# A change to a kernel

A Trainium2 kernel in raw Bass. Each change is traced through the code before it is run; then its result is given, and at the end why.

## The inputs

From the reference program:

~~~python
D_MODEL = 1024
BATCH = 1
SEQ = 256
DEPTH = 1
CHUNK = 64
LEFT_CHUNKS = 8
BAND = LEFT_CHUNKS + 1
ATTN_HEADS = 8
HEAD_DIM = 64
ATTN_WIDTH = ATTN_HEADS * HEAD_DIM
REL_MAX = 256
REL_SIZE = (CHUNK - 1) + REL_MAX + 1
SSM_WIDTH = D_MODEL // 2
SSM_GROUP = 16
SSM_GROUPS = SSM_WIDTH // SSM_GROUP
SSM_STATE = 64
DT_MIN = 0.001
DT_MAX = 0.1
N_BRANCHES = 2
IN_WIDTH = 3 * ATTN_WIDTH + SSM_WIDTH + N_BRANCHES * D_MODEL
N_EXPERTS = 32
TOP_K = 4
D_EXPERT = D_MODEL
SWIGLU_LIMIT = 7.0
SWIGLU_ALPHA = 1.702
EXPERT_BLOCK = 256
LN_EPS = 1e-5
DEEPNORM_ALPHA = (2 * DEPTH) ** 0.25
DEEPNORM_BETA = (8 * DEPTH) ** -0.25
NEG_INF = -1e30
kernel_name = "streaming_hybrid_relattn_s5_moe"
~~~

The reference program's inputs, by name, type and shape:

~~~text
x: float32 [1, 256, 1024]
ln_in_g: float32 [1024]
ln_in_b: float32 [1024]
w_in: float32 [1, 1024, 4096]
b_gate: float32 [1, 2048]
rel_bias: float32 [1, 8, 320]
lam_re: float32 [1, 32, 64]
lam_im: float32 [1, 32, 64]
log_dt: float32 [1, 32]
ssm_b_re: float32 [1, 32, 64, 16]
ssm_b_im: float32 [1, 32, 64, 16]
ssm_c_re: float32 [1, 32, 16, 64]
ssm_c_im: float32 [1, 32, 16, 64]
ssm_d: float32 [1, 512]
w_glu: float32 [1, 512, 1024]
w_up_attn: float32 [1, 512, 1024]
w_up_ssm: float32 [1, 512, 1024]
w_o: float32 [1, 1024, 1024]
ln1_g: float32 [1, 1024]
ln1_b: float32 [1, 1024]
router_w: float32 [1, 1024, 32]
router_b: float32 [1, 32]
w_gate_up: float32 [1, 32, 1024, 2048]
b_gate_up: float32 [1, 32, 2048]
w_down: float32 [1, 32, 1024, 1024]
b_down: float32 [1, 32, 1024]
ln2_g: float32 [1, 1024]
ln2_b: float32 [1, 1024]
~~~

## The kernel

This version passes the check below. Parts that the changes do not touch are left out, as marked.

~~~python
from contextlib import ExitStack
import numpy as np
import concourse.bass as bass
from concourse import mybir
F32 = mybir.dt.float32
I32 = mybir.dt.int32
U32 = mybir.dt.uint32
ALU = mybir.AluOpType
ACT = mybir.ActivationFunctionType
AX_X = mybir.AxisListType.X
P = 128
T = 256
TT = T // P
D = 1024
KD = D // P
AW = 512
KA = AW // P
HEADS, HD = 8, 64
CHUNK = 64
REL = 320
GS = 16
NST = 64
ST = 16
E = 32
TOPK = 4
CAP = 64
ROUNDS = T // CAP
PAIRS = E // 2
LIMIT = 7.0
SWALPHA = 1.702
EPS = 1e-5
ALPHA = 2.0 ** 0.25
MAGIC = 12582912.0
TWO_PI = 6.2831845
INV_2PI = float(1.0 / (2.0 * np.pi))
GELU_A, GELU_C = 0.044715, 0.7978845608028654
FAR = 1000.0
K_ORDER = [2, 3, 4, 5, 6, 7, 1, 0]
J_ORDER = [1, 0, 2, 3]
C_G, C_B, C_GATE, C_D, C_RE, C_IM, C_DT, C_END = 0, 8, 16, 32, 36, 52, 68, 84
O_ID, O_UP, O_SLOT, O_TIME, O_MASK, O_ALPHA, O_END = 0, 128, 256, 384, 640, 642, 770
def trunk_and_moe(nc, x, w_in, w_glu, w_ua, w_us, w_o, w_gu, w_dn, rel_bias, router_w, router_b,
                  cols_d, bc_d, consts_d, lnrows_d, bgu_d, bdn_d, out):
    with ExitStack() as ctx:
        def sb(name, shape, dt=F32):
            return ctx.enter_context(nc.sbuf_tensor(name, shape, dt))
        def sem(name):
            return ctx.enter_context(nc.semaphore(name))
# ... lines 49 to 54 left out
        BT = g1[:, 8192:9216].rearrange("p (r b m s) -> p r b m s", r=2, b=4, m=2)
# ... lines 56 to 62 left out
        QT = dn[:, 0:1024].rearrange("p (j t) -> p j t", j=KA)
        KT = dn[:, 2048:3072].rearrange("p (j t) -> p j t", j=KA)
        PT0 = dn[:, 0:2048].rearrange("p (h t) -> p h t", h=HEADS)
        PT1 = dn[:, 2048:3072].rearrange("p (h t) -> p h t", h=HEADS)
        V = dn[:, 3072:4096].rearrange("p (a n) -> p a n", a=TT)
        relb = dn[:, 4096:6144].rearrange("p (h j) -> p h j", h=HEADS)
        CT = dn[:, 6144:7168].rearrange("p (r i c) -> p r i c", r=2, i=ST)
# ... lines 70 to 74 left out
        XT = hT_mem[:, 0:1024].rearrange("p (k c) -> p k c", k=KD)
# ... lines 76 to 96 left out
        PG = mid[:, 1280:1536].rearrange("p (a s) -> p a s", a=TT)
# ... lines 98 to 111 left out
        posx = sb("posx", [P, TT, ROUNDS * E + 2])
        gx = sb("gx", [P, TT, ROUNDS * E])
# ... lines 114 to 116 left out
        mv = sb("mv", [P, TT, 2])
        rstd = sb("rstd", [P, TT])
# ... lines 119 to 121 left out
        logits = sb("logits", [P, TT, E])
        top = sb("top", [P, TT, 8])
        topi = sb("topi", [P, TT, 8], U32)
        topf = sb("topf", [P, TT, 8])
        ex = sb("ex", [P, TT, 8])
        mask = sb("mask", [P, TT, E])
        rwb = sb("rwb", [P, E])
        cmax = sb("cmax", [P, 1])
        cint = sb("cint", [P, 1], I32)
        rw = posx[:, :, :].rearrange("p a e -> p (a e)")[:, 0:KD * E].rearrange("p (k e) -> p k e", k=KD)
        oneh = attnT_m[:, 256:512].rearrange("p (a k e) -> p a k e", a=TT, k=TOPK)
        oneg = attnT_m[:, 512:768].rearrange("p (a k e) -> p a k e", a=TT, k=TOPK)
        GdT = attnT_m[:, 768:1024]
        ones = sb("ones", [P, P])
        ps = [ctx.enter_context(nc.psum_tensor(f"ps{i}", [P, 512], F32)) for i in range(8)]
        psA, psB, psY, psM = ps[4], ps[5], ps[6], ps[7]
        x_in = [sem(f"x_in{i}") for i in range(TT)]
        const_in, cols_in, bc_in, relb_in, rb_in = (sem(n) for n in ("const_in", "cols_in", "bc_in", "relb_in", "rb_in"))
        rw_in, lnin_in, ln1_in, bgu_in, bdn_in, ln2_in = (sem(n) for n in ("rw_in", "lnin_in", "ln1_in", "bgu_in", "bdn_in", "ln2_in"))
        w_loaded = [sem(f"w_loaded{s}") for s in range(4)]
        gu_loaded = [[sem(f"gu_loaded{a}_{k}") for k in range(KD)] for a in range(2)]
        dn_loaded = [sem(f"dn_loaded{j}") for j in range(4)]
        vec_chain, act_chain, pool_chain = sem("vec_chain"), sem("act_chain"), sem("pool_chain")
        xhat_ready, hT_psum, hT_act, hT_vec = sem("xhat_ready"), sem("hT_psum"), sem("hT_act"), sem("hT_vec")
        dt_ready, lam_ready, decay_ready, turn_ready, sin_ready, coef_ready = (
            sem(n) for n in ("dt_ready", "lam_ready", "decay_ready", "turn_ready", "sin_ready", "coef_ready"))
        ang_ready, table_ready = sem("ang_ready"), sem("table_ready")
        bt_ready, ct_ready, h_ready = sem("bt_ready"), sem("ct_ready"), sem("h_ready")
        proj_done, proj_act, proj_vec = sem("proj_done"), sem("proj_act"), sem("proj_vec")
# ... lines 151 to 157 left out
        logit_psum, top_ready, topexp, mask_ready, pos_psum, gd_ready, gdT_psum, gdT_ready = (
            sem(n) for n in ("logit_psum", "top_ready", "topexp", "mask_ready", "pos_psum", "gd_ready", "gdT_psum", "gdT_ready"))
        count_psum = sem("count_psum")
        gd_zero, bdn_zero = sem("gd_zero"), sem("bdn_zero")
        gdT_used, var_ready, rstd_ready = sem("gdT_used"), sem("var_ready"), sem("rstd_ready")
        slots_ready, count_ready, pad_ready = sem("slots_ready"), sem("count_ready"), sem("pad_ready")
        gtz_zero = sem("gtz_zero")
        p_ready, gather_psum, xt_ready = sem("p_ready"), sem("gather_psum"), sem("xt_ready")
        sel_ready, gu_done, gu_used, dn_used = sem("sel_ready"), sem("gu_done"), sem("gu_used"), sem("dn_used")
# ... lines 167 to 170 left out
        G_U, G_Q, G_K, G_V, G_GATE, G_US, G_UA, G_END = 0, 4, 8, 12, 16, 32, 40, 48
        B_GLU, B_US, B_UA, B_WO = 8, 9, 10, 11
        used_up = [(proj_done, g) for g in (4, 8, 12, 16, 20, 24, 28, 32)] + [(glu_psum, 4)]
        def h_half(tt, i):
            return h[:, tt, i * 512:(i + 1) * 512]
        def w_in_block(c0):
            return w_in[:, c0:c0 + 512].rearrange("(k p) n -> p k n", p=P)
# ... lines 178 to 180 left out
        def bank_of(g):
            return ps[g % 2][:, 0:T]
        def read_by_act(g):
            return g < G_US
        def group_read(g):
            mine = [i for i in range(g + 1) if read_by_act(i) == read_by_act(g)]
            return (proj_act if read_by_act(g) else proj_vec), len(mine)
        def gu_src(e, k):
            return w_gu[e, k * P:(k + 1) * P, :]
        def dn_src(e, j):
            return w_dn[e, 2 * j * P:2 * (j + 1) * P, :].rearrange("(k p) n -> p k n", p=P)
        block = ctx.enter_context(nc.Block())
        @block.sync
        def _(sp):
            def load_block(i):
                if i >= 4:
                    sp.wait_ge(*used_up[i - 4])
                src = blocks[i]
                nk = src.shape[1]
                dst = stream[i % 4].rearrange("p (k n) -> p k n", k=nk)
                for a in range(2):
                    ks = slice(a * nk // 2, (a + 1) * nk // 2)
                    sp.dma_start(dst[:, ks, :], src[:, ks, :]).then_inc(w_loaded[i % 4], 16)
            for tt in range(TT):
                sp.dma_start(h[:, tt, :], x[tt * P:(tt + 1) * P, :]).then_inc(x_in[tt], 16)
            load_block(0)
            sp.dma_start(bc_raw, bc_d).then_inc(bc_in, 16)
            for i in range(1, 4):
                load_block(i)
            for a in range(2):
                sp.dma_start(relb[CHUNK * a:CHUNK * a + CHUNK, :, :],
                             bass.AP(tensor=rel_bias.tensor, offset=0, ap=[[1, CHUNK], [REL, HEADS], [1, 256]])).then_inc(relb_in, 16)
            for i in range(4, len(blocks)):
                load_block(i)
            def load_gu(e, a, k):
                sp.dma_start(gu_ring[:, a, k, :], gu_src(e, k)).then_inc(gu_loaded[a][k], 16)
            def load_dn(e, j):
                sp.dma_start(dn_ring[:, 2 * j:2 * j + 2, :], dn_src(e, j)).then_inc(dn_loaded[j], 16)
# ... lines 219 to 228 left out
            load_gu(1, 1, 1)
            sp.wait_ge(proj_done, G_UA)
            load_gu(0, 0, 2)
            load_gu(0, 0, 3)
            sp.wait_ge(proj_done, G_END)
            load_gu(0, 0, 4)
            load_gu(0, 0, 5)
            sp.wait_ge(mix_ready, KD)
            load_gu(1, 1, 6)
            load_gu(1, 1, 7)
            sp.wait_ge(wo_done, 3)
            load_gu(0, 0, 6)
            load_gu(0, 0, 7)
            sp.wait_ge(wo_done, 4)
            load_gu(0, 0, 1)
            load_gu(0, 0, 0)
            def gu_loads(n, e, a):
                for i, k in enumerate(K_ORDER):
                    if i % 2 == 0:
                        sp.wait_ge(gu_used, n * KD + (i + 2 - 2 * KD))
                    sp.dma_start(gu_ring[:, a, k, :],
                                 w_gu[bass.ds(e, 1), k * P:(k + 1) * P, :].rearrange("o p n -> (o p) n")).then_inc(gu_loaded[a][k], 16)
            def dn_loads(n, e):
                for i, j in enumerate(J_ORDER):
                    if i % 2 == 0:
                        sp.wait_ge(dn_used, n * 4 + (i + 2 - 4))
                    sp.dma_start(dn_ring[:, 2 * j:2 * j + 2, :],
                                 w_dn[bass.ds(e, 1), 2 * j * P:2 * (j + 1) * P, :].rearrange("o (k p) n -> p (o k) n", p=P)).then_inc(dn_loaded[j], 16)
            swap = PAIRS - 3
            with sp.Fori(1, swap) as it:
                gu_loads(it * 2, it * 2, 0)
                dn_loads(it * 2 - 1, it * 2 - 1)
                gu_loads(it * 2 + 1, it * 2 + 1, 1)
                dn_loads(it * 2, it * 2)
            gu_loads(2 * swap, 2 * swap, 0)
            dn_loads(2 * swap - 1, 2 * swap - 1)
            dn_loads(2 * swap, 2 * swap)
            gu_loads(2 * swap + 1, 2 * swap + 1, 1)
            dn_loads(2 * swap + 1, 2 * swap + 1)
            with sp.Fori(swap + 1, PAIRS) as it:
                for a in range(2):
                    gu_loads(it * 2 + a, it * 2 + a, a)
                    dn_loads(it * 2 + a, it * 2 + a)
            sp.wait_ge(count_ready, 1)
# ... lines 273 to 282 left out
            for tt in range(TT):
                for i in range(2):
                    sp.wait_ge(out_ready, 2 * tt + i + 1)
                    sp.dma_start(out[tt * P:(tt + 1) * P, i * 512:(i + 1) * 512], h_half(tt, i)).then_inc(out_done, 16)
            sp.wait_ge(out_done, 2 * 16 * TT)
        @block.scalar
        def _(act):
            chain = [0]
            def link(ins):
                chain[0] += 1
                ins.then_inc(act_chain, 1)
                act.wait_ge(act_chain, chain[0])
            act.dma_start(cols[:, :], cols_d).then_inc(cols_in, 16)
            act.dma_start(consts[:, :], consts_d).then_inc(const_in, 16)
            act.dma_start(rwb[:, :], router_b.to_broadcast([P, E])).then_inc(rb_in, 16)
            act.dma_start(rw, router_w.rearrange("(k p) e -> p k e", p=P)).then_inc(rw_in, 16)
            act.wait_ge(cols_in, 16)
            act.activation(lamw[:, 0, :], cols[:, C_DT:C_DT + ST], ACT.Exp).then_inc(dt_ready, 1)
            act.wait_ge(lam_ready, 1)
            act.activation(decay[:, :], lamw[:, 1, :], ACT.Exp).then_inc(decay_ready, 1)
            def tables(b):
                act.wait_ge(ang_ready, b + 1)
                link(act.activation(cosT[:, b], sinT[:, b], ACT.Sin, scale=TWO_PI / 2))
                link(act.activation(sinT[:, b], sinT[:, b], ACT.Sin, scale=TWO_PI))
                link(act.activation(cosT[:, b], cosT[:, b], ACT.Square))
                act.activation(cosT[:, b], cosT[:, b], ACT.Copy, scale=-2.0, bias=1.0).then_inc(table_ready, 1)
# ... lines 309 to 359 left out
            for i in (1, 3, 5):
                act.wait_ge(pt_psum, i + 1)
                dst = (PT0[:, 2 * i:2 * i + 2, :] if i < 4 else PT1[:, 4 * (i - 4):4 * (i - 4) + 4, :])
                act.activation(dst.rearrange("p h t -> p (h t)"), ps[2 + i][:, :], ACT.Copy).then_inc(pt_act, 1)
            for tt in range(TT):
                act.wait_ge(h1T_psum, 2 * tt + 2)
                act.activation(h1T[:, 4:8, tt * P:(tt + 1) * P], ps[2 * tt + 1][:, :].rearrange("p (k t) -> p k t", k=4), ACT.Copy).then_inc(h1T_act, 1)
                act.wait_ge(top_ready, tt + 1)
                act.activation(ex[:, tt, 0:TOPK], top[:, tt, 0:TOPK], ACT.Exp, bias=topf[:, tt, 7:8],
                               accum_out=ex[:, tt, 4:5]).then_inc(topexp, 1)
            for i, bank in ((0, psM), (1, psA)):
                act.wait_ge(gather_psum, i + 1)
                act.activation(XT[:, 4 * i:4 * i + 4, :].rearrange("p k c -> p (k c)"), bank[:, :], ACT.Copy).then_inc(xt_ready, 1)
            act.wait_ge(gdT_psum, TT)
            act.activation(GdT, psY[:, 0:256], ACT.Copy).then_inc(gdT_ready, 1)
            def pair_work(it):
                for a in range(2):
                    n = it * 2 + a
                    act.wait_ge(xg_ready, n + 1)
                    act.activation(sig, xg, ACT.Sigmoid, scale=SWALPHA).then_inc(sig_ready, 1)
                    if a == 1:
                        act.wait_ge(gather_psum, it * 2 + 3)
                        act.activation(XT[:, 0:4, :].rearrange("p k c -> p (k c)"), psM[:, :], ACT.Copy).then_inc(xt_ready, 1)
                    act.wait_ge(gt_psum, n + 2)
                    act.activation(GTz[0:64, a, 0, :], psY[0:64, 0:256], ACT.Copy).then_inc(gt_ready, 1)
# ... lines 385 to 387 left out
                    if a == 1:
                        act.wait_ge(gather_psum, it * 2 + 4)
                        act.activation(XT[:, 4:8, :].rearrange("p k c -> p (k c)"), psA[:, :], ACT.Copy).then_inc(xt_ready, 1)
            with act.Fori(0, PAIRS) as it:
                pair_work(it)
# ... lines 393 to 401 left out
        def _(pool):
            chain = [0]
            def link(ins):
                chain[0] += 1
                ins.then_inc(pool_chain, 1)
                pool.wait_ge(pool_chain, chain[0])
            norms = [0]
            def inverse_deviation(tt):
                norms[0] += 1
                pool.wait_ge(var_ready, norms[0])
                pool.tensor_tensor(rstd[:, tt:tt + 1], mv[:, tt, 1:2], half_power[:, :], ALU.pow).then_inc(rstd_ready, 1)
            pool.memset(ones[:, :], 1.0).then_inc(pad_ready, 1)
            link(pool.memset(CT, 0.0))
# ... lines 415 to 446 left out
            link(pool.tensor_tensor(h[:, :, :], h[:, :, :], rows[:, 0, :].unsqueeze(1).to_broadcast([P, TT, D]), ALU.mult))
            pool.tensor_tensor(h[:, :, :], h[:, :, :], rows[:, 1, :].unsqueeze(1).to_broadcast([P, TT, D]), ALU.add).then_inc(h_ready, 1)
            for tt in range(TT):
                inverse_deviation(tt)
            pool.wait_ge(ln1_done, 2 * TT)
            pool.wait_ge(logit_psum, TT)
            pool.memset(Gd, 0.0).then_inc(gd_zero, 1)
            pool.dma_start(bgu, bgu_d).then_inc(bgu_in, 16)
            def pair_work(it, pair):
                for a in range(2):
                    n, e = it * 2 + a, pair * 2 + a
                    pool.wait_ge(gu_done, n + 1)
                    picked = ident.rearrange("p (q e) -> p q e", q=4)[:, :, bass.ds(e, 1)].to_broadcast([P, 4, CAP])
                    pool.tensor_tensor(sel4[a], picked, ones[:, 0:CAP].unsqueeze(1).to_broadcast([P, 4, CAP]), ALU.mult).then_inc(sel_ready, 1)
# ... lines 461 to 482 left out
        def _(dve):
            chain = [0]
            def link(ins):
                chain[0] += 1
                ins.then_inc(vec_chain, 1)
                dve.wait_ge(vec_chain, chain[0])
            norms = [0]
            def half_stats(tt, i, v):
                chain[0] += 1
                dve.bn_stats(stat[:, tt, i, :], v).then_inc(vec_chain, 1)
            def norm_rows(tt, signal, halves, gain=None, shift=None):
                dve.wait_ge(vec_chain, chain[0])
                norms[0] += 1
                link(dve.bn_aggr(mv[:, tt, :], stat[:, tt, :, :].rearrange("p a b -> p (a b)")))
                dve.tensor_scalar(mv[:, tt, 1:2], mv[:, tt, 1:2], EPS, None, ALU.add).then_inc(var_ready, 1)
                if gain is not None:
                    for i in range(2):
                        chain[0] += 1
                        dve.scalar_tensor_tensor(out=h_half(tt, i), in0=halves[i], scalar=mv[:, tt, 0:1], in1=gain[:, i * 512:(i + 1) * 512],
                                                 op0=ALU.subtract, op1=ALU.mult).then_inc(vec_chain, 1)
                    dve.wait_ge(vec_chain, chain[0])
                dve.wait_ge(rstd_ready, norms[0])
                for i in range(2):
                    if gain is None:
                        dve.tensor_scalar(h_half(tt, i), halves[i], mv[:, tt, 0:1], rstd[:, tt:tt + 1], ALU.subtract, ALU.mult).then_inc(signal, 1)
                    else:
                        dve.scalar_tensor_tensor(out=h_half(tt, i), in0=h_half(tt, i), scalar=rstd[:, tt:tt + 1], in1=shift[:, i * 512:(i + 1) * 512],
                                                 op0=ALU.mult, op1=ALU.add).then_inc(signal, 1)
            for tt in range(TT):
                dve.wait_ge(x_in[tt], 16)
                for i in range(2):
                    half_stats(tt, i, h_half(tt, i))
                norm_rows(tt, xhat_ready, [h_half(tt, i) for i in range(2)])
            L = lambda i: lamw[:, i, :]
            lre, lim = cols[:, C_RE:C_RE + ST], cols[:, C_IM:C_IM + ST]
            dve.wait_ge(cols_in, 16)
            dve.wait_ge(dt_ready, 1)
            dve.tensor_tensor(L(1), lre, L(0), ALU.mult).then_inc(lam_ready, 1)
            link(dve.tensor_tensor(L(2), lim, L(0), ALU.mult))
            link(dve.tensor_scalar(L(3), L(2), INV_2PI, None, ALU.mult))
            link(dve.tensor_scalar(L(4), L(3), MAGIC, -MAGIC, ALU.add, ALU.add))
            dve.tensor_tensor(turn[:, :], L(3), L(4), ALU.subtract).then_inc(turn_ready, 1)
            dve.wait_ge(turn_ready, 1)
            for k in (2, 3, 6, 7):
                dve.wait_ge(hT_psum, k // 2 + 1)
                dve.tensor_scalar(hT[:, k, :], ps[4 + k // 2][:, (k % 2) * T:(k % 2) * T + T], cols[:, C_G + k:C_G + k + 1],
                                  cols[:, C_B + k:C_B + k + 1], ALU.mult, ALU.add).then_inc(hT_vec, 1)
            def phases(b):
                ang = sinT[:, b]
                if b == 0:
                    dve.wait_ge(const_in, 16)
                link(dve.tensor_tensor(ang, times.unsqueeze(1).to_broadcast([P, 4, T]),
                                       turn[:, 4 * b:4 * b + 4].unsqueeze(2).to_broadcast([P, 4, T]), ALU.mult))
                link(dve.tensor_scalar(tmp, ang, MAGIC, -MAGIC, ALU.add, ALU.add))
                dve.tensor_tensor(ang, ang, tmp, ALU.subtract).then_inc(ang_ready, 1)
                dve.wait_ge(ang_ready, b + 1)
            phases(0)
# ... lines 540 to 559 left out
            def ssm_block(b):
# ... lines 561 to 563 left out
                for j in range(2):
# ... lines 565 to 570 left out
                    chain[0] += 2
                    dve.tensor_tensor(z_re[:, v], z_re[:, v], tmp_both[:, :, 1], ALU.add).then_inc(vec_chain, 1)
                    dve.tensor_tensor(z_im[:, v], z_im[:, v], tmp_both[:, :, 0], ALU.subtract).then_inc(vec_chain, 1)
                    dve.wait_ge(vec_chain, chain[0])
                for zz in (z_re, z_im):
                    for i in range(4):
                        n = 4 * b + i
                        dve.tensor_tensor_scan(zz[:, i], decay[:, n:n + 1].to_broadcast([P, T]), zz[:, i], 0.0,
                                               ALU.mult, ALU.add).then_inc(vec_chain, 1)
                        chain[0] += 1
                dve.wait_ge(vec_chain, chain[0])
                if b >= 1:
                    dve.wait_ge(y_psum, b)
                chain[0] += 2
                dve.tensor_tensor(s_re, z_re, cs, ALU.mult).then_inc(vec_chain, 1)
                dve.tensor_tensor(tmp, z_im, sn, ALU.mult).then_inc(vec_chain, 1)
                dve.wait_ge(vec_chain, chain[0])
                link(dve.tensor_tensor(s_re, s_re, tmp, ALU.subtract))
                chain[0] += 2
                dve.tensor_tensor(s_im, z_re, sn, ALU.mult).then_inc(vec_chain, 1)
                dve.tensor_tensor(tmp, z_im, cs, ALU.mult).then_inc(vec_chain, 1)
                dve.wait_ge(vec_chain, chain[0])
                dve.tensor_tensor(s_im, s_im, tmp, ALU.add).then_inc(s_ready, 1)
                dve.wait_ge(s_ready, b + 1)
            def y_block(b):
                dve.wait_ge(y_psum, b + 1)
                dve.scalar_tensor_tensor(out=uT[:, b, :], in0=uT[:, b, :], scalar=cols[:, C_D + b:C_D + b + 1],
                                         in1=ps[6 + b // 2][:, (b % 2) * 256:(b % 2) * 256 + 256], op0=ALU.mult, op1=ALU.add).then_inc(y_used, 1)
            ssm_block(0)
            phases(2)
# ... lines 601 to 615 left out
            for a, Sx in ((1, S1), (0, S0)):
                for c in range(2):
# ... lines 618 to 620 left out
                    for half in range(2 * (a + 1)):
                        dve.wait_ge(score_psum, half // 2 + 1 if a else 3)
                        hs = 2 if a else 4
                        hh = slice(4 * (half // 2) + half % 2, 4 * (half // 2) + half % 2 + 2 * hs - 1, 2)
                        src = ps[2 + half] if a else ps[6 + half]
                        src = src[q, :].rearrange("p (h k) -> p h k", h=hs)[:, :, 0:nk]
                        dve.tensor_tensor(Sx[q, hh, 0:nk], src, relb[q, hh, rev], ALU.add).then_inc(score_used, 1)
            dve.wait_ge(score_used, 12)
            for a, Sx in ((0, S0), (1, S1)):
                link(dve.tensor_reduce(negmax[:, a, :], Sx, AX_X, ALU.max))
            dve.tensor_scalar(negmax[:, :, :], negmax[:, :, :], -1.0, None, ALU.mult).then_inc(max_ready, 1)
            dve.wait_ge(gelu_sig, 1)
            dve.tensor_tensor(uT, uT, gel, ALU.mult).then_inc(gelu_ready, 1)
            def normalize(a, Sx):
                dve.tensor_tensor(Sx, Sx, psums[:, a, :].unsqueeze(2).to_broadcast([P, HEADS, P * (a + 1)]), ALU.mult).then_inc(p_norm, 1)
# ... lines 636 to 643 left out
            normalize(1, S1)
            dve.wait_ge(proj_act, G_US)
            def gated_ssm(n):
                dve.wait_ge(proj_done, G_US + n + 1)
                dve.tensor_tensor(mixT[:, n, :], bank_of(G_US + n), gatesT[:, 8 + n, :], ALU.mult).then_inc(proj_vec, 1)
            for n in range(4):
                gated_ssm(n)
            for i in (0, 2, 4):
                dve.wait_ge(pt_psum, i + 1)
                dst = (PT0[:, 2 * i:2 * i + 2, :] if i < 4 else PT1[:, 4 * (i - 4):4 * (i - 4) + 4, :])
                dve.tensor_copy(dst.rearrange("p h t -> p (h t)"), ps[2 + i][:, :]).then_inc(pt_vec, 1)
            gated_ssm(4)
            gated_ssm(5)
# ... lines 657 to 661 left out
            for n in range(8):
                dve.wait_ge(proj_done, G_UA + n + 1)
                if n >= 2:
                    dve.wait_ge(mix_ready, n - 1)
                dve.tensor_tensor(gel[:, n % 2, :], bank_of(G_UA + n), gatesT[:, n, :], ALU.mult).then_inc(proj_vec, 1)
                dve.wait_ge(proj_vec, 8 + n + 1)
                dve.tensor_tensor(mixT[:, n, :], mixT[:, n, :], gel[:, n % 2, :], ALU.add).then_inc(mix_ready, 1)
            dve.wait_ge(h_ready, 1)
            dve.wait_ge(ln1_in, 32)
            def residual(tt, i):
                dve.wait_ge(wo_done, 2 * tt + i + 1)
                link(dve.scalar_tensor_tensor(out=h_half(tt, i), in0=h_half(tt, i), scalar=ALPHA, in1=ps[4 + 2 * tt + i][:, :],
                                              op0=ALU.mult, op1=ALU.add))
                half_stats(tt, i, h_half(tt, i))
            def new_h(tt):
                norm_rows(tt, ln1_done, [h_half(tt, i) for i in range(2)], rows[:, 0, :], rows[:, 1, :])
                dve.wait_ge(ln1_done, 2 * tt + 2)
                dve.wait_ge(h1T_psum, 2 * tt + 1)
                dve.tensor_copy(h1T[:, 0:4, tt * P:(tt + 1) * P], ps[2 * tt][:, :].rearrange("p (k t) -> p k t", k=4)).then_inc(h1T_vec, 1)
            iota_e = times[:, 0:E].unsqueeze(1).to_broadcast([P, TOPK, E])
            def choose(a):
                dve.wait_ge(logit_psum, a + 1)
                link(dve.tensor_tensor(logits[:, a, :], ps[4 + a][:, 0:E], rwb[:, :], ALU.add))
                link(dve.max(top[:, a, :], logits[:, a, :]))
                link(dve.max_index(topi[:, a, :], top[:, a, :], logits[:, a, :]))
                chain[0] += 1
                dve.tensor_copy(topf[:, a, 0:7], topi[:, a, 0:7]).then_inc(vec_chain, 1)
                dve.tensor_scalar(topf[:, a, 7:8], top[:, a, 0:1], -1.0, None, ALU.mult).then_inc(top_ready, 1)
                dve.wait_ge(vec_chain, chain[0])
                link(dve.tensor_tensor(oneh[:, a], iota_e, topf[:, a, 0:TOPK].unsqueeze(2).to_broadcast([P, TOPK, E]), ALU.is_equal))
                dve.tensor_reduce(mask[:, a, :], oneh[:, a].rearrange("p k e -> p e k"), AX_X, ALU.add).then_inc(mask_ready, 1)
            def gates(a):
                dve.wait_ge(topexp, a + 1)
                link(dve.reciprocal(ex[:, a, 5:6], ex[:, a, 4:5]))
                link(dve.tensor_scalar(ex[:, a, 0:TOPK], ex[:, a, 0:TOPK], ex[:, a, 5:6], None, ALU.mult))
                link(dve.tensor_tensor(oneg[:, a], oneh[:, a], ex[:, a, 0:TOPK].unsqueeze(2).to_broadcast([P, TOPK, E]), ALU.mult))
            def first_slots(tt):
                dve.wait_ge(mask_ready, tt + 1)
                dve.wait_ge(pos_psum, tt + 1)
                link(dve.scalar_tensor_tensor(out=logits[:, tt, :], in0=mask[:, tt, :], scalar=FAR,
                                              in1=ps[6][:, tt * E:(tt + 1) * E], op0=ALU.mult, op1=ALU.add))
                link(dve.tensor_scalar(posx[:, tt, 0:E], logits[:, tt, :], -FAR, None, ALU.add))
                for a in range(2):
                    dve.tensor_scalar(Pm[:, tt, CAP * a:CAP * a + CAP], slots[:, 0:CAP], posx[:, tt, a:a + 1], None, ALU.is_equal).then_inc(p_ready, 1)
            residual(0, 0)
            residual(0, 1)
            new_h(0)
            residual(1, 0)
            dve.wait_ge(rb_in, 16)
            choose(0)
            residual(1, 1)
            new_h(1)
            gates(0)
            dve.wait_ge(logit_psum, TT)
            first_slots(0)
            choose(1)
            first_slots(1)
            dve.wait_ge(count_psum, 1)
            link(dve.tensor_reduce(cmax[:, :], ps[5][:, 2 * E:3 * E], AX_X, ALU.max))
            dve.tensor_copy(cint[:, :], cmax[:, :]).then_inc(count_ready, 1)
            gates(1)
            dve.wait_ge(gd_zero, 1)
            for a in range(TT):
                dve.tensor_reduce(Gd[:, a, 0:E], oneg[:, a].rearrange("p k e -> p e k"), AX_X, ALU.add).then_inc(gd_ready, 1)
            def next_rows(it_next):
                for tt in range(TT):
                    for a in range(2):
                        where = posx[:, tt, bass.ds(it_next * 2 + a, 1)]
                        dve.tensor_scalar(Pm[:, tt, CAP * a:CAP * a + CAP], slots[:, 0:CAP], where, None, ALU.is_equal).then_inc(p_ready, 1)
            for r in range(1, ROUNDS):
                dve.tensor_scalar(posx[:, :, r * E:(r + 1) * E], logits[:, :, :], -FAR - CAP * r, None, ALU.add).then_inc(slots_ready, 1)
            dve.wait_ge(gd_ready, TT)
            for r in range(ROUNDS):
                dve.tensor_copy(gx[:, :, r * E:(r + 1) * E], Gd[:, :, 0:E]).then_inc(slots_ready, 1)
            dve.memset(posx[:, :, ROUNDS * E:], -FAR).then_inc(slots_ready, 1)
            dve.wait_ge(slots_ready, 2 * ROUNDS)
            dve.wait_ge(count_ready, 1)
            dve.memset(cmax[:, :], 0.0).then_inc(ab_free, 1)
            def pair_work(it):
                for a in range(2):
# ... lines 742 to 749 left out
                    dve.wait_ge(gu_done, n + 3)
                    dve.tensor_scalar(xg, psA[:, :], LIMIT, None, ALU.min).then_inc(xg_ready, 1)
                    dve.tensor_scalar(xl, psB[:, :], LIMIT, -LIMIT, ALU.min, ALU.max).then_inc(ab_free, 1)
                    dve.wait_ge(xg_ready, n + 1)
                    dve.wait_ge(ab_free, n + 2)
                    dve.scalar_tensor_tensor(out=xl, in0=xl, scalar=1.0, in1=xg, op0=ALU.add, op1=ALU.mult).then_inc(lin_ready, 1)
                    dve.wait_ge(lin_ready, n + 1)
                    dve.wait_ge(sig_ready, n + 1)
# ... lines 758 to 778 left out
        def _(pe):
            pe.wait_ge(const_in, 16)
            for tt in range(TT):
                for k in range(KD):
                    if k % 4 == 0:
                        pe.wait_ge(xhat_ready, 2 * tt + k // 4 + 1)
                    c = (k % 2) * 256 + tt * P
                    ins = pe.transpose(ps[4 + k // 2][:, c:c + P], h[:, tt, k * P:(k + 1) * P], ident)
                    if tt == TT - 1 and k % 2:
                        ins.then_inc(hT_psum, 1)
            def project(g, blk, nk, lhs, rhs):
                if g in (0, G_Q, G_K, G_V, G_GATE, G_GATE + 4, G_GATE + 8, G_GATE + 12, G_US, G_UA):
                    pe.wait_ge(w_loaded[blk % 4], 32 * (blk // 4 + 1))
                if g >= 2:
                    pe.wait_ge(*group_read(g - 2))
                for k in range(nk):
                    if g == 0:
                        pe.wait_ge(*((hT_act, hT_vec)[k // 2 % 2], 2 * (k // 4) + k % 2 + 1))
                    ins = pe.matmul(bank_of(g), lhs(k), rhs(k), start=(k == 0), stop=(k == nk - 1))
                ins.then_inc(proj_done, 1)
            def from_h(g0, blk):
                wv = stream[blk % 4].rearrange("p (k n) -> p k n", k=KD)
                for j in range(4):
                    if g0 == G_V:
                        a, c = divmod(j, 2)
                        project(g0 + j, blk, KD, lambda k: hT[:, k, a * P:(a + 1) * P], lambda k: wv[:, k, c * 256:(c + 1) * 256])
                    else:
                        project(g0 + j, blk, KD, lambda k: wv[:, k, j * P:(j + 1) * P], lambda k: hT[:, k, :])
            def inputs_of_states(b):
                if b == 0:
                    pe.wait_ge(bt_ready, 2)
                    pe.wait_ge(proj_act, 4)
                else:
                    pe.wait_ge(bu_used, 8 * b)
                for r in range(2):
                    for i in range(4):
                        q = slice(32 * i, 32 * i + 32)
                        ins = pe.matmul(ps[2 + i][:, r * 256:r * 256 + 256],
                                        BT[q, r, b].rearrange("p m s -> p (m s)"), uT[q, b, :], start=True, stop=True)
                ins.then_inc(bu_psum, 1)
            def outputs_of_states(b):
                pe.wait_ge(s_ready, b + 1)
                if b % 2:
                    pe.wait_ge(y_used, b)
                if b == 0:
                    pe.wait_ge(ct_ready, 1)
                for r, s in ((0, s_re), (1, s_im)):
                    for i in range(4):
                        ins = pe.matmul(ps[6 + b // 2][32 * i:32 * i + 32, (b % 2) * 256:(b % 2) * 256 + 256],
                                        CT[:, r, 4 * b + i, :], s[:, i, :], start=(r == 0), stop=(r == 1), skip_group_check=True)
                ins.then_inc(y_psum, 1)
# ... lines 830 to 844 left out
            pe.wait_ge(bu_used, 32)
            def score(hd, q, nk, dst):
                c = slice(64 * (hd % 2), 64 * (hd % 2) + 64)
                return pe.matmul(dst, QT[c, hd // 2, q], KT[c, hd // 2, 0:nk], start=True, stop=True)
            for two in range(2):
                for hd in range(4 * two, 4 * two + 4):
                    c = hd // 2 % 2 * 256
                    ins = score(hd, slice(P, 2 * P), 256, ps[2 + 2 * two + hd % 2][:, c:c + 256])
                ins.then_inc(score_psum, 1)
            pe.wait_ge(y_used, 4)
            for hd in range(HEADS):
                ins = score(hd, slice(0, P), P, ps[6 + hd % 2][:, hd // 2 * P:hd // 2 * P + P])
            ins.then_inc(score_psum, 1)
            from_h(G_GATE + 12, 7)
            wg = stream[B_GLU % 4].rearrange("p (k n) -> p k n", k=KA)
            pe.wait_ge(w_loaded[B_GLU % 4], 32 * (B_GLU // 4 + 1))
            pe.wait_ge(gelu_ready, 1)
            for bank, c0 in ((4, AW), (2, 0)):
                for i in range(4):
                    for k in range(KA):
                        ins = pe.matmul(ps[bank + i // 2][:, (i % 2) * 256:(i % 2) * 256 + 256], wg[:, k, c0 + i * P:c0 + (i + 1) * P], uT[:, k, :],
                                        start=(k == 0), stop=(k == KA - 1), skip_group_check=True)
                    if i % 2:
                        ins.then_inc(glu_psum, 1)
            wu = stream[B_US % 4].rearrange("p (k n) -> p k n", k=KA)
            def up_ssm(n):
                project(G_US + n, B_US, KA, lambda k: wu[:, k, n * P:(n + 1) * P], lambda k: ssmT[:, k, :])
# ... lines 872 to 896 left out
                    ins.then_inc(pv_psum, 1)
            up_ssm(6)
            up_ssm(7)
            pe.wait_ge(attn_ready, 2)
            wa = stream[B_UA % 4].rearrange("p (k n) -> p k n", k=KA)
            for n in range(8):
                project(G_UA + n, B_UA, KA, lambda k: wa[:, k, n * P:(n + 1) * P], lambda k: attnT[:, k, :])
            def out_projection(tt, hf, ks=range(KD)):
                blk = B_WO + hf
                pe.wait_ge(w_loaded[blk % 4], 32 * (blk // 4 + 1))
                wo = stream[blk % 4].rearrange("p (k n) -> p k n", k=KD)
                for k in ks:
                    if tt == 0 and hf == 0:
                        pe.wait_ge(mix_ready, k + 1)
                    ins = pe.matmul(ps[4 + 2 * tt + hf][:, :], mixT[:, k, tt * P:(tt + 1) * P], wo[:, k, :], start=(k == 0), stop=(k == KD - 1))
                if k == KD - 1:
                    ins.then_inc(wo_done, 1)
            def transpose_h1(tt):
                for k in range(KD):
                    if k % 4 == 0:
                        pe.wait_ge(ln1_done, 2 * tt + k // 4 + 1)
                    ins = pe.transpose(ps[2 * tt + k // 4][:, (k % 4) * P:(k % 4) * P + P], h[:, tt, k * P:(k + 1) * P], ident)
                    if k % 4 == 3:
                        ins.then_inc(h1T_psum, 1)
            def route(tt):
                pe.wait_ge(h1T_act, tt + 1)
                pe.wait_ge(h1T_vec, tt + 1)
                for k in range(KD):
                    ins = pe.matmul(ps[4 + tt][:, 0:E], h1T[:, k, tt * P:(tt + 1) * P], rw[:, k, :], start=(k == 0), stop=(k == KD - 1))
                ins.then_inc(logit_psum, 1)
            def start_sums(tt):
                for hf in range(2):
                    pe.matmul(ps[2 * tt + hf][:, :], alpha_id, h[:, tt, hf * 512:(hf + 1) * 512], start=True, stop=False, skip_group_check=True)
# ... lines 930 to 943 left out
            route(1)
            def gather(i, bank, tiles=range(TT)):
                for tt in tiles:
                    for k in range(4 * i, 4 * i + 4):
                        ins = pe.matmul(bank[:, (k % 4) * P:(k % 4) * P + P], h[:, tt, k * P:(k + 1) * P], Pm[:, tt, :],
                                        start=(tt == 0 and k % 4 == 0), stop=(tt == TT - 1), skip_group_check=True)
                if TT - 1 in tiles:
                    ins.then_inc(gather_psum, 1)
            pe.wait_ge(p_ready, 2)
            gather(0, psM, [0])
            gather(1, psA, [0])
            pe.wait_ge(mask_ready, 2)
            pe.matmul(ps[6][:, E:2 * E], upper, mask[:, 1, :], start=False, stop=True, skip_group_check=True).then_inc(pos_psum, 1)
            for tt in range(TT):
                ins = pe.matmul(ps[5][:, 2 * E:3 * E], ones[:, :], mask[:, tt, :], start=(tt == 0), stop=(tt == TT - 1))
            ins.then_inc(count_psum, 1)
            pe.wait_ge(p_ready, 4)
            gather(0, psM, [1])
            gather(1, psA, [1])
            def transpose_gates():
                pe.wait_ge(gd_ready, TT)
                for tt in range(TT):
                    pe.transpose(psY[:, tt * P:(tt + 1) * P], Gd[:, tt, :], ident).then_inc(gdT_psum, 1)
            def bias_sums():
                pe.wait_ge(gdT_ready, 1)
                pe.wait_ge(bdn_in, 16)
                pe.wait_ge(bdn_zero, 2)
                for tt in range(TT):
                    for hf in range(2):
                        ins = pe.matmul(ps[2 * tt + hf][:, :], GdT[:, tt * P:(tt + 1) * P], bdn[:, hf * 512:(hf + 1) * 512],
                                        start=False, stop=False, skip_group_check=True)
                ins.then_inc(gdT_used, 1)
# ... lines 976 to 978 left out
            def combine(a, n):
                pe.wait_ge(y_ready, n + 1)
                pe.wait_ge(gt_ready, n * 2 + 2)
                for tt in range(TT):
                    for hf in range(2):
                        pe.matmul(ps[2 * tt + hf][:, :], GTz[:, a, hf, tt * P:(tt + 1) * P], ysb, start=False, stop=False, skip_group_check=True).then_inc(combined, 1)
            def pair_work(it, first=False):
                for a in range(2):
                    n = it * 2 + a
                    if a == 0:
                        pe.wait_ge(xt_ready, it * 2 + 2)
                    pe.wait_ge(ab_free, n + 1)
                    for i, k in enumerate(K_ORDER):
                        pe.wait_ge(gu_loaded[a][k], it * 16 + 16)
                        for q in range(4):
                            bank, hf = (psA, psB)[q // 2], q % 2
                            ins = pe.matmul(bank[64 * hf:64 * hf + 64, :], XT[:, k, CAP * a:CAP * a + CAP], gu_ring[:, a, k, q * 512:(q + 1) * 512],
                                            start=(i == 0), stop=False, skip_group_check=True)
                        ins.then_inc(gu_used, 1)
                    if first and a == 0:
                        transpose_gates()
                    pe.wait_ge(sel_ready, n + 1)
                    for q in range(4):
# ... lines 1002 to 1015 left out
                    if a == 0:
                        pe.wait_ge(p_ready, it * 4 + 8)
                        pe.wait_ge(xt_ready, it * 2 + 2)
                        gather(0, psM)
                    pe.wait_ge(act_ready, n + 1)
# ... lines 1021 to 1046 left out
def _consts():
    c = np.zeros((P, O_END), np.float32)
    c[:, O_ID:O_ID + 128] = np.eye(P)
    c[:, O_ALPHA:O_ALPHA + 128] = np.eye(P) * ALPHA
    c[:, O_UP:O_UP + 128] = np.triu(np.ones((P, P)), 1)
    c[:, O_SLOT:O_SLOT + 128] = np.tile(np.arange(CAP), 2)[None]
    c[:, O_TIME:O_TIME + 256] = np.arange(T)[None]
    c[np.arange(P), O_MASK + np.arange(P) // GS % 2] = 1
    return c
def kernel(**inputs):
# ... lines 1057 to 1059 left out
    def by_partition(v):
        return v.reshape(-1, P).T
    def by_state(v):
        return v.reshape(ST, 2 * NST).T
# ... lines 1064 to 1078 left out
    for name, v in arrays.items():
        v = np.ascontiguousarray(v)
        ins[f"in_{name}_dram"] = v
        aps.append(nc.dram_tensor(f"in_{name}_dram", v.shape, mybir.dt.from_np(v.dtype), kind="ExternalInput").ap())
    aps.append(nc.dram_tensor("out_0_dram", (T, D), F32, kind="ExternalOutput").ap())
# ... lines 1084 to 1087 left out
~~~

## The check

Each version is built for the chip and then run in the instruction-level simulator with its race detector on. The run must end, and the outputs must be finite and agree with the reference within bounds. A version can fail by a data race, a semaphore race, a deadlock, NaN or inf, wrong values, a read of memory that it has not written, or a refusal by the build. The simulator fills memory that was never written with NaN and refuses most reads of bytes that still belong to an earlier tile.

## Change 1, to the kernel above

~~~diff
--- before.py
+++ after.py
@@ -128,16 +128,17 @@
         rwb = sb("rwb", [P, E])
         cmax = sb("cmax", [P, 1])
         cint = sb("cint", [P, 1], I32)
-        rw = posx[:, :, :].rearrange("p a e -> p (a e)")[:, 0:KD * E].rearrange("p (k e) -> p k e", k=KD)
+        rw = gx[:, :, :].rearrange("p a e -> p (a e)")[:, 0:KD * E].rearrange("p (k e) -> p k e", k=KD)
         oneh = attnT_m[:, 256:512].rearrange("p (a k e) -> p a k e", a=TT, k=TOPK)
         oneg = attnT_m[:, 512:768].rearrange("p (a k e) -> p a k e", a=TT, k=TOPK)
         GdT = attnT_m[:, 768:1024]
         ones = sb("ones", [P, P])
         ps = [ctx.enter_context(nc.psum_tensor(f"ps{i}", [P, 512], F32)) for i in range(8)]
         psA, psB, psY, psM = ps[4], ps[5], ps[6], ps[7]
-        x_in = [sem(f"x_in{i}") for i in range(TT)]
+        x_in = [sem(f"x_in{i}") for i in range(2 * TT)]
         const_in, cols_in, bc_in, relb_in, rb_in = (sem(n) for n in ("const_in", "cols_in", "bc_in", "relb_in", "rb_in"))
         rw_in, lnin_in, ln1_in, bgu_in, bdn_in, ln2_in = (sem(n) for n in ("rw_in", "lnin_in", "ln1_in", "bgu_in", "bdn_in", "ln2_in"))
+        w_first = [sem(f"w_first{a}") for a in range(2)]
         w_loaded = [sem(f"w_loaded{s}") for s in range(4)]
         gu_loaded = [[sem(f"gu_loaded{a}_{k}") for k in range(KD)] for a in range(2)]
         dn_loaded = [sem(f"dn_loaded{j}") for j in range(4)]
@@ -200,9 +201,10 @@
                 dst = stream[i % 4].rearrange("p (k n) -> p k n", k=nk)
                 for a in range(2):
                     ks = slice(a * nk // 2, (a + 1) * nk // 2)
-                    sp.dma_start(dst[:, ks, :], src[:, ks, :]).then_inc(w_loaded[i % 4], 16)
+                    sp.dma_start(dst[:, ks, :], src[:, ks, :]).then_inc(w_first[a] if i == 0 else w_loaded[i % 4], 16)
             for tt in range(TT):
-                sp.dma_start(h[:, tt, :], x[tt * P:(tt + 1) * P, :]).then_inc(x_in[tt], 16)
+                for i in range(2):
+                    sp.dma_start(h_half(tt, i), x[tt * P:(tt + 1) * P, i * 512:(i + 1) * 512]).then_inc(x_in[2 * tt + i], 16)
             load_block(0)
             sp.dma_start(bc_raw, bc_d).then_inc(bc_in, 16)
             for i in range(1, 4):
@@ -242,10 +244,10 @@
             sp.wait_ge(wo_done, 4)
             load_gu(0, 0, 1)
             load_gu(0, 0, 0)
-            def gu_loads(n, e, a):
+            def gu_loads(n, e, a, chunks_at_once=2):
                 for i, k in enumerate(K_ORDER):
-                    if i % 2 == 0:
-                        sp.wait_ge(gu_used, n * KD + (i + 2 - 2 * KD))
+                    if i % chunks_at_once == 0:
+                        sp.wait_ge(gu_used, n * KD + (i + chunks_at_once - 2 * KD))
                     sp.dma_start(gu_ring[:, a, k, :],
                                  w_gu[bass.ds(e, 1), k * P:(k + 1) * P, :].rearrange("o p n -> (o p) n")).then_inc(gu_loaded[a][k], 16)
             def dn_loads(n, e):
@@ -255,12 +257,12 @@
                     sp.dma_start(dn_ring[:, 2 * j:2 * j + 2, :],
                                  w_dn[bass.ds(e, 1), 2 * j * P:2 * (j + 1) * P, :].rearrange("o (k p) n -> p (o k) n", p=P)).then_inc(dn_loaded[j], 16)
             swap = PAIRS - 3
+            gu_loads(2, 2, 0, 1)
             with sp.Fori(1, swap) as it:
-                gu_loads(it * 2, it * 2, 0)
                 dn_loads(it * 2 - 1, it * 2 - 1)
                 gu_loads(it * 2 + 1, it * 2 + 1, 1)
                 dn_loads(it * 2, it * 2)
-            gu_loads(2 * swap, 2 * swap, 0)
+                gu_loads(it * 2 + 2, it * 2 + 2, 0)
             dn_loads(2 * swap - 1, 2 * swap - 1)
             dn_loads(2 * swap, 2 * swap)
             gu_loads(2 * swap + 1, 2 * swap + 1, 1)
@@ -367,7 +369,7 @@
                 act.wait_ge(top_ready, tt + 1)
                 act.activation(ex[:, tt, 0:TOPK], top[:, tt, 0:TOPK], ACT.Exp, bias=topf[:, tt, 7:8],
                                accum_out=ex[:, tt, 4:5]).then_inc(topexp, 1)
-            for i, bank in ((0, psM), (1, psA)):
+            for i, bank in ((0, psA), (1, psM)):
                 act.wait_ge(gather_psum, i + 1)
                 act.activation(XT[:, 4 * i:4 * i + 4, :].rearrange("p k c -> p (k c)"), bank[:, :], ACT.Copy).then_inc(xt_ready, 1)
             act.wait_ge(gdT_psum, TT)
@@ -490,29 +492,36 @@
             def half_stats(tt, i, v):
                 chain[0] += 1
                 dve.bn_stats(stat[:, tt, i, :], v).then_inc(vec_chain, 1)
-            def norm_rows(tt, signal, halves, gain=None, shift=None):
+            def variance(tt):
                 dve.wait_ge(vec_chain, chain[0])
                 norms[0] += 1
                 link(dve.bn_aggr(mv[:, tt, :], stat[:, tt, :, :].rearrange("p a b -> p (a b)")))
                 dve.tensor_scalar(mv[:, tt, 1:2], mv[:, tt, 1:2], EPS, None, ALU.add).then_inc(var_ready, 1)
-                if gain is not None:
-                    for i in range(2):
-                        chain[0] += 1
-                        dve.scalar_tensor_tensor(out=h_half(tt, i), in0=halves[i], scalar=mv[:, tt, 0:1], in1=gain[:, i * 512:(i + 1) * 512],
-                                                 op0=ALU.subtract, op1=ALU.mult).then_inc(vec_chain, 1)
-                    dve.wait_ge(vec_chain, chain[0])
+            def norm_rows(tt, signal, halves, gain, shift):
+                variance(tt)
+                for i in range(2):
+                    chain[0] += 1
+                    dve.scalar_tensor_tensor(out=h_half(tt, i), in0=halves[i], scalar=mv[:, tt, 0:1], in1=gain[:, i * 512:(i + 1) * 512],
+                                             op0=ALU.subtract, op1=ALU.mult).then_inc(vec_chain, 1)
+                dve.wait_ge(vec_chain, chain[0])
                 dve.wait_ge(rstd_ready, norms[0])
                 for i in range(2):
-                    if gain is None:
-                        dve.tensor_scalar(h_half(tt, i), halves[i], mv[:, tt, 0:1], rstd[:, tt:tt + 1], ALU.subtract, ALU.mult).then_inc(signal, 1)
-                    else:
-                        dve.scalar_tensor_tensor(out=h_half(tt, i), in0=h_half(tt, i), scalar=rstd[:, tt:tt + 1], in1=shift[:, i * 512:(i + 1) * 512],
-                                                 op0=ALU.mult, op1=ALU.add).then_inc(signal, 1)
-            for tt in range(TT):
-                dve.wait_ge(x_in[tt], 16)
+                    dve.scalar_tensor_tensor(out=h_half(tt, i), in0=h_half(tt, i), scalar=rstd[:, tt:tt + 1], in1=shift[:, i * 512:(i + 1) * 512],
+                                             op0=ALU.mult, op1=ALU.add).then_inc(signal, 1)
+            def center(tt):
+                dve.wait_ge(rstd_ready, tt + 1)
                 for i in range(2):
-                    half_stats(tt, i, h_half(tt, i))
-                norm_rows(tt, xhat_ready, [h_half(tt, i) for i in range(2)])
+                    dve.tensor_scalar(h_half(tt, i), h_half(tt, i), mv[:, tt, 0:1], rstd[:, tt:tt + 1], ALU.subtract, ALU.mult).then_inc(xhat_ready, 1)
+            for i in range(2):
+                dve.wait_ge(x_in[i], 16)
+                half_stats(0, i, h_half(0, i))
+            variance(0)
+            for i in range(2):
+                dve.wait_ge(x_in[2 + i], 16)
+                half_stats(1, i, h_half(1, i))
+            center(0)
+            variance(1)
+            center(1)
             L = lambda i: lamw[:, i, :]
             lre, lim = cols[:, C_RE:C_RE + ST], cols[:, C_IM:C_IM + ST]
             dve.wait_ge(cols_in, 16)
@@ -712,7 +721,6 @@
             residual(1, 1)
             new_h(1)
             gates(0)
-            dve.wait_ge(logit_psum, TT)
             first_slots(0)
             choose(1)
             first_slots(1)
@@ -786,13 +794,17 @@
                     ins = pe.transpose(ps[4 + k // 2][:, c:c + P], h[:, tt, k * P:(k + 1) * P], ident)
                     if tt == TT - 1 and k % 2:
                         ins.then_inc(hT_psum, 1)
+            def w_there(blk):
+                return w_loaded[blk % 4], 32 * (blk // 4 + (blk % 4 > 0))
             def project(g, blk, nk, lhs, rhs):
-                if g in (0, G_Q, G_K, G_V, G_GATE, G_GATE + 4, G_GATE + 8, G_GATE + 12, G_US, G_UA):
-                    pe.wait_ge(w_loaded[blk % 4], 32 * (blk // 4 + 1))
+                if g in (G_Q, G_K, G_V, G_GATE, G_GATE + 4, G_GATE + 8, G_GATE + 12, G_US, G_UA):
+                    pe.wait_ge(*w_there(blk))
                 if g >= 2:
                     pe.wait_ge(*group_read(g - 2))
                 for k in range(nk):
                     if g == 0:
+                        if k % 4 == 0:
+                            pe.wait_ge(w_first[k // 4], 16)
                         pe.wait_ge(*((hT_act, hT_vec)[k // 2 % 2], 2 * (k // 4) + k % 2 + 1))
                     ins = pe.matmul(bank_of(g), lhs(k), rhs(k), start=(k == 0), stop=(k == nk - 1))
                 ins.then_inc(proj_done, 1)
@@ -857,7 +869,7 @@
             ins.then_inc(score_psum, 1)
             from_h(G_GATE + 12, 7)
             wg = stream[B_GLU % 4].rearrange("p (k n) -> p k n", k=KA)
-            pe.wait_ge(w_loaded[B_GLU % 4], 32 * (B_GLU // 4 + 1))
+            pe.wait_ge(*w_there(B_GLU))
             pe.wait_ge(gelu_ready, 1)
             for bank, c0 in ((4, AW), (2, 0)):
                 for i in range(4):
@@ -903,7 +915,7 @@
                 project(G_UA + n, B_UA, KA, lambda k: wa[:, k, n * P:(n + 1) * P], lambda k: attnT[:, k, :])
             def out_projection(tt, hf, ks=range(KD)):
                 blk = B_WO + hf
-                pe.wait_ge(w_loaded[blk % 4], 32 * (blk // 4 + 1))
+                pe.wait_ge(*w_there(blk))
                 wo = stream[blk % 4].rearrange("p (k n) -> p k n", k=KD)
                 for k in ks:
                     if tt == 0 and hf == 0:
@@ -950,16 +962,16 @@
                 if TT - 1 in tiles:
                     ins.then_inc(gather_psum, 1)
             pe.wait_ge(p_ready, 2)
-            gather(0, psM, [0])
-            gather(1, psA, [0])
+            gather(0, psA, [0])
             pe.wait_ge(mask_ready, 2)
             pe.matmul(ps[6][:, E:2 * E], upper, mask[:, 1, :], start=False, stop=True, skip_group_check=True).then_inc(pos_psum, 1)
+            gather(1, psM, [0])
             for tt in range(TT):
                 ins = pe.matmul(ps[5][:, 2 * E:3 * E], ones[:, :], mask[:, tt, :], start=(tt == 0), stop=(tt == TT - 1))
             ins.then_inc(count_psum, 1)
             pe.wait_ge(p_ready, 4)
-            gather(0, psM, [1])
-            gather(1, psA, [1])
+            gather(0, psA, [1])
+            gather(1, psM, [1])
             def transpose_gates():
                 pe.wait_ge(gd_ready, TT)
                 for tt in range(TT):
@@ -986,9 +998,11 @@
                 for a in range(2):
                     n = it * 2 + a
                     if a == 0:
-                        pe.wait_ge(xt_ready, it * 2 + 2)
+                        pe.wait_ge(xt_ready, 1 if first else it * 2 + 2)
                     pe.wait_ge(ab_free, n + 1)
                     for i, k in enumerate(K_ORDER):
+                        if first and a == 0 and i == 2:
+                            pe.wait_ge(xt_ready, 2)
                         pe.wait_ge(gu_loaded[a][k], it * 16 + 16)
                         for q in range(4):
                             bank, hf = (psA, psB)[q // 2], q % 2
~~~

### Trace

1. Hunks in order.
- `rw` becomes a view of `gx` instead of `posx`.
- `x_in` grows from 2 to 4 semaphores; `w_first` adds 2.
- Block 0's two DMAs signal `w_first[a]`; `x` loads by half rows.
- `gu_loads` gains `chunks_at_once`; the load for even experts moves from the head of the `Fori` body to its tail, with a prologue for n=2.
- ACT's first two XT copies take psA (ps4) then psM (ps7).
- `norm_rows` is split into `variance`, `center` and a remainder; the opening norm is interleaved.
- `dve.wait_ge(logit_psum, TT)` before `first_slots(0)` goes.
- `w_there` replaces the stream counts; `project` waits on `w_first` for g=0.
- Gather banks swap and the second gather moves behind the pos matmul.
- The first `pair_work` starts at `xt_ready` 1 and waits for 2 at i=2.

2. Does `rw` fit in `gx`, and who overwrites it? `gx` is [128, 2, 128], 256 columns; `KD * E` = 256, an exact fit. ACT's DMA writes it with `rw_in`. The printed write is `dve.tensor_copy(gx[:, :, r * E:(r + 1) * E], ...)`, after `choose(1)`, whose first line is `dve.wait_ge(logit_psum, a + 1)` = 2. `route(1)` signals that on its last matmul, so both routes have finished reading `rw`. `posx` now has no loaded contents: columns 0:32 come from `first_slots`, 32:128 from r=1..3, 128:130 from the memset. The `slots_ready` count stays 3+4+1 = 8 = `2 * ROUNDS`. No early reader of `posx` is left uncovered in print.

3. What did the removed `logit_psum` wait protect? `first_slots(0)` writes `logits[:, 0]`, `posx[:, 0, 0:E]` and `Pm[:, 0]`, and reads ps6 columns 0:32. Its posx write could have hit `rw` during `route(1)`; step 2 moves that away. `route(1)` writes ps5, not ps6. The final write to ps6 waits for `mask_ready` 2, given in `choose(1)` behind `first_slots(0)`, whose ps6 read is linked. The seed for ps6 columns E:2E and the first `pos_psum` signal are in left-out lines, as is `Pm`'s placement. If a ps6 write followed that signal before `route(1)`, the missing wait would matter; nothing printed shows one, so this remains a reservation.

4. Is the input norm ordered? Tile 0: stats move `vec_chain` to 1, 2; `variance(0)` waits 2, `bn_aggr` makes 3, the add signals `var_ready` 1. Tile 1 stats make 4, 5. `center(0)` waits `rstd_ready` 1, given by Pool after `var_ready` 1, so mv and rstd are complete. Its in-place write over h tile 0 follows the stats readers, already waited at 2. `variance(1)` waits 5, links 6, signals `var_ready` 2; `center(1)` waits `rstd_ready` 2. `xhat_ready` counts 1, 2 for tile 0 and 3, 4 for tile 1, as PE expects. `norms` is 2 afterwards, so `new_h` takes 3 and 4. Each half has its own `x_in` semaphore waited at 16. The visible caller of `norm_rows` passes gain and shift; the final norm's call is left out.

5. Do the stream counts hold? Block 0 no longer increments `w_loaded[0]`. Block 4 makes 32 and block 8 makes 64; `w_there(4)` is 32*(1+0)=32 and `w_there(8)` is 64. Block 1 gives 32, block 5 gives 64, block 11 gives 96: the extra one applies to remainders above 0. For g=0, k=0 waits `w_first[0]` and k=4 waits `w_first[1]`, each 16; the halves are chunks 0:4 and 4:8. Groups 1 to 3 follow on PE. The Trainium skill says a DMA's data has all landed only at the full 16; one DMA per `w_first` semaphore makes that unambiguous.

6. Does the expert load rotation lose or duplicate one? Swap = 13. Before: gu 2, dn 1, gu 3, dn 2, gu 4, ... The prologue issues gu 2; trip it=1 issues dn 1, gu 3, dn 2, gu 4; trip 6 issues dn 11, gu 13, dn 12, gu 14; the last, it=12, issues dn 23, gu 25, dn 24, gu 26. The removed post-loop load was 2*13 = 26. The sequence is identical. In the prologue the wait is 16 + i + 1 - 16 = i+1, the count after expert 0's i-th chunk in `K_ORDER`, precisely the slot overwritten. With the default 2 the formula is unchanged. No cycle arises, since PE's expert 0 needs none of the n=2 loads.

7. Do the swapped gather banks collide? `gather(0, psA, [0])` starts after `p_ready` 2; ps4's logits were read by `choose(0)`, linked earlier on DVE. DVE then reads ps5 in `choose(1)`, a different bank. The pos matmul and `gather(1, psM, [0])` follow `mask_ready` 2; the residual read of ps7 finished before. The count matmul clears ps5 only after `choose(1)` read its logits. The accumulation halves stay in separate banks: k=0 with start clears ps4 and k=4 clears ps7, the other columns overwrite on clear bits, and tile 1 adds. The ps5 and ps6 matmuls between them do not touch those bits. The PSUM page gives this clearing as per bank and quadrant.

8. Does ACT read the matching bank? `gather_psum` 1 comes from psA with chunks 0:4, copied to `XT[:, 0:4]`; 2 comes from psM with chunks 4:8. Its psA read can overlap PE writing psM, which are different banks.

9. Can the first expert start after only one XT copy? `xt_ready` 1 means psA was drained. `ab_free` 1 comes from the cmax memset, behind the linked reduction of ps5, so psB is free too. i=0,1 are k=2,3, inside `XT[:, 0:4]`; i=2 is k=4 and waits 2, and every remaining k is covered. While PE writes ps4/ps5, ACT may still read ps7 and write `XT[:, 4:8]`: disjoint banks and columns. The next `gather(0, psM)` is after the wait for 2. For a non-first trip the count is unchanged.

10. Legality and space: the two bank readers remain ACT and DVE, half-row DMAs are [128, 512] with contiguous rows, and no SBUF tensor is added. Four semaphores are added against the 256 on the core, of which some are reserved; the printed names stay below that, though some declarations are left out.

11. Ranking: no certain fault is found. The riskiest new accesses are the first expert's early writes to psA, closed by `xt_ready` 1, and the earlier `first_slots(0)`, closed for weights by moving `rw` to `gx` but relying on unprinted ps6 seeding and `Pm` placement. The forecast is a pass, with that reservation.

Verdict before the run: it passes the check (chance of passing: 84 in 100).

### Result

The version passed the check.

## Why change 1 passed

A near version failed with a data race:

~~~text
PsumBankConflict: PSUM bank conflict (core 0): Activation READ(ps4) and the earlier PE WRITE(ps4) both use PSUM bank 4, partitions 0-31, and nothing orders them: the earlier instruction is PE instruction #580 and engine Activation is only synchronized with PE instructions through #575.
Prior Instruction I-2632 :  PE Matmult wait:S[gu_loaded0_3]>=16 out=[dt.float32@ps4_set:[[512, 64], [1, 512]]] in=[dt.float32@gu_ring_set+6144:[[32768, 128], [1, 512]], dt.float32@hT_mem_set+384:[[2048, 128], [1, 64]]] start_tensor_calc=False stop_tensor_calc=False tile_size=(128, 64) tile_position=(0, 0) 
[cut]
~~~

From that version to this one:

~~~diff
--- before.py
+++ after.py
@@ -370,5 +370,5 @@
                 act.activation(ex[:, tt, 0:TOPK], top[:, tt, 0:TOPK], ACT.Exp, bias=topf[:, tt, 7:8],
                                accum_out=ex[:, tt, 4:5]).then_inc(topexp, 1)
-            for i, bank in ((0, psM), (1, psA)):
+            for i, bank in ((0, psA), (1, psM)):
                 act.wait_ge(gather_psum, i + 1)
                 act.activation(XT[:, 4 * i:4 * i + 4, :].rearrange("p k c -> p (k c)"), bank[:, :], ACT.Copy).then_inc(xt_ready, 1)
@@ -963,14 +963,14 @@
                     ins.then_inc(gather_psum, 1)
             pe.wait_ge(p_ready, 2)
-            gather(0, psM, [0])
+            gather(0, psA, [0])
             pe.wait_ge(mask_ready, 2)
             pe.matmul(ps[6][:, E:2 * E], upper, mask[:, 1, :], start=False, stop=True, skip_group_check=True).then_inc(pos_psum, 1)
-            gather(1, psA, [0])
+            gather(1, psM, [0])
             for tt in range(TT):
                 ins = pe.matmul(ps[5][:, 2 * E:3 * E], ones[:, :], mask[:, tt, :], start=(tt == 0), stop=(tt == TT - 1))
             ins.then_inc(count_psum, 1)
             pe.wait_ge(p_ready, 4)
-            gather(0, psM, [1])
-            gather(1, psA, [1])
+            gather(0, psA, [1])
+            gather(1, psM, [1])
             def transpose_gates():
                 pe.wait_ge(gd_ready, TT)
@@ -999,9 +999,9 @@
                     n = it * 2 + a
                     if a == 0:
-                        pe.wait_ge(xt_ready, it * 2 + 1)
+                        pe.wait_ge(xt_ready, 1 if first else it * 2 + 2)
                     pe.wait_ge(ab_free, n + 1)
                     for i, k in enumerate(K_ORDER):
-                        if a == 0 and i == 2:
-                            pe.wait_ge(xt_ready, it * 2 + 2)
+                        if first and a == 0 and i == 2:
+                            pe.wait_ge(xt_ready, 2)
                         pe.wait_ge(gu_loaded[a][k], it * 16 + 16)
                         for q in range(4):
~~~

The most fragile place is the first expert's early start, `pe.wait_ge(xt_ready, 1 if first else it * 2 + 2)`. After one XT copy, PE writes psA and psB, so that copy must be the one that drains psA. ACT's `for i, bank in ((0, psA), (1, psM)):` and the matching `gather(0, psA, ...)` make it so. `K_ORDER` starts with chunks 2 and 3, both in `XT[:, 0:4]`, and `pe.wait_ge(xt_ready, 2)` precedes chunk 4.

The near version drained psM first and waited for `it * 2 + 1`. PE then wrote psA while ACT's second copy could still read it. The message fits that exactly: a PE Matmult waiting `gu_loaded0_3>=16`, reading `hT_mem_set+384` (chunk 3) and writing `ps4`, against `Activation READ(ps4)`. The value 16 places it in the first pair, so the read is likely the second initial XT copy.

Later trips still take psM first and psA second, so they need both copies; `it * 2 + 2` restores that.

The deciding rule is in the message and in the Trainium skill's PSUM page: two engines on one bank and quadrant must be ordered, whatever the addresses. In the original kernel the wait for both copies protected these lines.

On a chip. No chip run of this version is shown, and a pass in the simulator leaves that open.

The trace in hindsight. The forecast was right. Step 9 decided it: it tied `xt_ready` 1 to psA being drained, chunks 2 and 3 to `XT[:, 0:4]`, and chunk 4 to the wait for 2; step 8 supplied the matching order of copies. Step 3's "final write to ps6" is only the last position matmul: `psY` is `ps[6]`, and `transpose_gates` writes it later. Recounted: the stream waits 32, 64, 96, the prologue's i+1, the norm chain's 1 to 6 and the 256 columns of `rw` all hold. Step 3's reservation about the ps6 seeding and `Pm` rested on left-out lines; the result shows no race there in the simulator. Step 4 left the final norm's call unseen, and step 9 takes the call that passes `first` from unprinted lines.

To carry over. When a consumer is started after the first of two PSUM drains, check that the first drain frees the bank the consumer writes, as well as that its data is ready, and check later trips separately if they drain in another order.
